# A change to a kernel

A Trainium2 kernel in raw Bass. Each change is traced through the code before it is run; then its result is given, and at the end why.

## The inputs

From the reference program:

~~~python
D_MODEL = 1024
BATCH = 1
SEQ = 1024
DEPTH = 1
DEC_BATCH = 8
DEC_SEQ = 1
PAST_LEN = 1024
PAGE_SIZE = 128
MIX_WIDTH = D_MODEL
HEAD_DIM = 64
CONV_A_WIDTH = MIX_WIDTH // 4
CONV_A_KERNEL = 31
H_DELTA = (3 * MIX_WIDTH) // (8 * HEAD_DIM)
H_FOX = (3 * MIX_WIDTH) // (8 * HEAD_DIM)
DELTA_WIDTH = H_DELTA * HEAD_DIM
FOX_WIDTH = H_FOX * HEAD_DIM
SHORT_CONV = 4
DELTA_CHUNK = 64
Q_BLOCK = 128
FORGET_BIAS_INIT = 2.0
D_FF = ((-(-8 * D_MODEL // 3) + 255) // 256) * 256
SPLITS = [
    CONV_A_WIDTH,
    2 * CONV_A_WIDTH,
    2 * CONV_A_WIDTH + 3 * DELTA_WIDTH,
    2 * CONV_A_WIDTH + 4 * DELTA_WIDTH,
    2 * CONV_A_WIDTH + 4 * DELTA_WIDTH + H_DELTA,
    2 * CONV_A_WIDTH + 4 * DELTA_WIDTH + 2 * H_DELTA,
    2 * CONV_A_WIDTH + 4 * DELTA_WIDTH + 2 * H_DELTA + 3 * FOX_WIDTH,
]
N_IN = SPLITS[-1] + H_FOX
kernel_name = 'hymba_conformer_gdn_fox_step'
~~~

The reference program's inputs, by name, type and shape:

~~~text
x_prompt: float32 [1, 1024, 1024]
x_sample: float32 [8, 1, 1024]
cache_k: float32 [1, 80, 128, 6, 64]
cache_v: float32 [1, 80, 128, 6, 64]
cache_logf: float32 [1, 80, 128, 6]
page_table: int32 [8, 8]
state_conv_a: float32 [1, 8, 30, 256]
state_conv_b: float32 [1, 8, 3, 1152]
state_delta: float32 [1, 8, 6, 64, 64]
w_in: float32 [1, 1024, 3218]
conv_a_w: float32 [1, 31, 256]
conv_a_b: float32 [1, 256]
ln_a_g: float32 [1, 256]
ln_a_b: float32 [1, 256]
conv_b_w: float32 [1, 4, 1152]
a_log: float32 [1, 6]
dt_bias: float32 [1, 6]
norm_b_g: float32 [1, 64]
f_bias: float32 [1, 6]
w_out: float32 [1, 1024, 1024]
g_pre_mix: float32 [1, 1024]
g_post_mix: float32 [1, 1024]
g_pre_ffn: float32 [1, 1024]
g_post_ffn: float32 [1, 1024]
w_gate: float32 [1, 1024, 2816]
w_up: float32 [1, 1024, 2816]
w_down: float32 [1, 2816, 1024]
~~~

## The kernel

This version passes the check below. Parts that the changes do not touch are left out, as marked.

~~~python
from contextlib import ExitStack
import concourse.bass as bass
import numpy as np
from concourse import mybir
F32 = mybir.dt.float32
F32R = mybir.dt.float32r
I32 = mybir.dt.int32
ALU = mybir.AluOpType
ACT = mybir.ActivationFunctionType
AX_X = mybir.AxisListType.X
P = 128
D = 1024
SEQ = 1024
NS = 8
T = SEQ + NS
KD = D // P
NG = 3
TG = T // NG
NT = 12
TT = T // NT
HD = 64
H = 6
PAIRS = H // 2
DW = H * HD
CA = 256
KA = 31
# ... lines 27 to 29 left out
NC = SEQ // P
PAGE = 128
NPAGE = 8
# ... lines 33 to 41 left out
T_A, T_GATE, T_QB, T_KB, T_VB, T_Z, T_QC, T_KC = 0, 2, 4, 7, 10, 13, 16, 19
# ... lines 43 to 46 left out
G_PRE_MIX, G_POST_MIX, G_PRE_FFN, G_POST_FFN, CONV_A_B, LN_G, LN_B, CONV_A_W = 0, 8, 16, 24, 32, 34, 36, 38
# ... lines 48 to 51 left out
O_CONST = BASE
O_VTOK = O_CONST + 16640
O_PROJ = O_VTOK + 9 * NV * 4 + 24
O_H = O_PROJ + NPROJ * T * 4
O_W = O_H + 2 * KD * T * 4
O_END = 229344
COLS = KD * T * 4
O_FOX = O_END - 3 * NS * NPAGE * H * 4 - 1024
# ... lines 60 to 72 left out
def semaphores(nc, ctx, *names):
    got = [nc.alloc_semaphore(n) for n in names]
    ctx.own.extend(got)
    return got
# ... lines 77 to 86 left out
    m.ident = put("ident", [P, P])
# ... lines 88 to 115 left out
    at = nc.alloc_sbuf_tensor_at
# ... lines 117 to 133 left out
    at = nc.alloc_sbuf_tensor_at
# ... lines 135 to 147 left out
    at = nc.alloc_sbuf_tensor_at
# ... lines 149 to 172 left out
        src = m.rows_dram[e, :, c].unsqueeze(0).broadcast_to([HD, 2, 2 * PAIRS * HD])
# ... lines 174 to 177 left out
class RowNorm:
    def __init__(self, nc, ctx, tag, off):
        at = nc.alloc_sbuf_tensor_at
        self.sums, self.mean, self.root, self.work = [
            at(f"{tag}_{t}", [P, NC + 1], F32, offset=off + n * 64) for n, t in enumerate(("sums", "mean", "root", "work"))]
        self.squared, self.with_eps, self.rooted, self.inverted, self.chain = semaphores(
            nc, ctx, *[f"{tag}_{n}" for n in ("squared", "with_eps", "rooted", "inverted", "chain")])
        self.steps = 0
    def square(self, act, src, junk, c, n):
        act.activation(junk, src, ACT.Square, accum_out=self.sums[0:n, c:c + 1]).then_inc(self.squared, 1)
    def take_root(self, act, batch, c, n, count=1):
        act.wait_ge(self.with_eps, batch + 1)
        act.activation(self.root[0:n, c:c + count], self.mean[0:n, c:c + count], ACT.Sqrt).then_inc(self.rooted, 1)
    def take_mean(self, dve, c, n, count=1, seen=None):
        dve.wait_ge(self.squared, c + count if seen is None else seen)
        dve.tensor_scalar(self.mean[0:n, c:c + count], self.sums[0:n, c:c + count], 1.0 / D, RMS_EPS, ALU.mult,
                          ALU.add).then_inc(self.with_eps, 1)
    def invert(self, dve, batch, c, n, count=1):
        r, w, mean = [t[0:n, c:c + count] for t in (self.root, self.work, self.mean)]
        def step(instruction):
            instruction.then_inc(self.chain, 1)
            self.steps += 1
            dve.wait_ge(self.chain, self.steps)
        dve.wait_ge(self.rooted, batch + 1)
        step(dve.reciprocal(r, r))
        if count == 1:
            step(dve.tensor_scalar(w, r, r, mean, ALU.mult, ALU.mult))
            step(dve.tensor_scalar(w, w, -0.5, 1.5, ALU.mult, ALU.add))
            dve.tensor_scalar(r, r, w, None, ALU.mult).then_inc(self.inverted, 1)
            return
        step(dve.tensor_tensor(w, r, r, ALU.mult))
        step(dve.tensor_tensor(w, w, mean, ALU.mult))
        step(dve.tensor_scalar(w, w, -0.5, 1.5, ALU.mult, ALU.add))
        dve.tensor_tensor(r, r, w, ALU.mult).then_inc(self.inverted, 1)
    def factor(self, c, n):
        return self.root[0:n, c:c + 1]
# ... lines 214 to 223 left out
def inverse_root(dve, step, small, rooted):
    dve.wait_ge(rooted, 1)
    step(dve.reciprocal(small[:, 1], small[:, 1]))
    step(dve.tensor_tensor(small[:, 2], small[:, 1], small[:, 1], ALU.mult))
    step(dve.tensor_tensor(small[:, 2], small[:, 2], small[:, 0], ALU.mult))
    step(dve.tensor_scalar(small[:, 2], small[:, 2], -0.5, 1.5, ALU.mult, ALU.add))
    return dve.tensor_tensor(small[:, 1], small[:, 1], small[:, 2], ALU.mult)
class WeightRing:
    def __init__(self, nc, ctx, tag, off):
        at = nc.alloc_sbuf_tensor_at
# ... lines 234 to 239 left out
        at = nc.alloc_sbuf_tensor_at
        tiles = NC + 1
        rows_of = lambda c: P if c < NC else NS
# ... lines 243 to 264 left out
        x_in = semaphores(nc, ctx, *[f"x_in{n}" for n in range(4)])
# ... lines 266 to 320 left out
                def square(c):
                    n = rows_of(c)
                    act.wait_ge(x_in[c % 4], 16 * (c // 4 + 1))
                    if c >= 3:
                        act.wait_ge(turned, c - 2)
                    norm.square(act, x[c % 4][0:n], xs[c % 3][0:n], c, n)
                    norm.take_root(act, c, c, n)
# ... lines 328 to 442 left out
def project_and_convolve(nc, m, h_hi, h_lo, begun):
    with Phase(nc) as ctx:
        at = nc.alloc_sbuf_tensor_at
# ... lines 446 to 467 left out
        of_tile = lambda t: O_PROJ + t * T * 4
        in_z = Place(of_tile(T_Z), of_tile(T_QC))
# ... lines 470 to 476 left out
        sa_rows = in_k("sa_rows", [4 * (KA - 1), 2, CA])
        tap_a = in_k("tap_a", [P, NS, KA - 1])
# ... lines 479 to 489 stand in the diff
        in_a.at = of_tile(T_A) + 4608
        own_scored = in_a("own_scored", [NS, DW])
        neg_c = in_a("neg_c", [P, H, NC])
        cum_rows = in_a("cum_rows", [H * NC, 3, P])
        root_a = at("pc_root_a", [NG * 32, TG], F32, offset=O_FOX + NS * NPAGE * H * 4)
        root_a_hl = at("pc_root_a_hl", [NG * 32, TG], F32R, offset=O_FOX + NS * NPAGE * H * 4)
        work_a = at("pc_work_a", [NG * 32, TG], F32, offset=in_a.at - 3 * P * 4)
# ... lines 497 to 514 left out
        u = pad[:, :, KA - 1:]
        sq_a = pad[:, :, 0:T]
# ... lines 517 to 528 stand in the diff
        k_stored = semaphores(nc, ctx, *[f"pc_k_stored{b0}" for b0 in range(2)])
        args, exps, ones, logs, gates_done, later_summed, own_done, k_own_stored, gates_stored, head_cut = semaphores(
            nc, ctx, *["gt_" + n for n in ("args", "exps", "ones", "logs", "done", "later_summed", "own_done", "k_own_stored", "stored", "head_cut")])
        cum_exps, beta_exp_done = semaphores(nc, ctx, "gt_cum_exps", "gt_beta_exp")
        (first_kept, first_argued, first_decayed, first_scaled, first_q_exp, first_qd, first_lower, first_qk, first_chosen,
         first_t_done) = semaphores(nc, ctx, *["d0_" + n for n in (
# ... lines 535 to 537 left out
        group = lambda g: slice(g * TG, (g + 1) * TG)
# ... lines 539 to 569 left out
        number = {what: n for n, what in enumerate(side_work)}
# ... lines 571 to 579 left out
        with nc.Block() as block:
            @block.sync
            def _(sp):
                for n in range(2):
                    sp.dma_start(sa_rows[:, n], m.state_conv_a[0, n * 4:(n + 1) * 4].rearrange(
                        "b w c -> (b w) c")).then_inc(states_in, 16)
                sp.dma_start(sb_rows[:], m.state_conv_b[0].rearrange("b w c -> (b w) c")).then_inc(states_in, 16)
                sp.dma_start(m.o_conv_a_s[0, :, 0:KA - 2], m.state_conv_a[0, :, 1:KA - 1]).then_inc(stored, 16)
                sp.dma_start(m.o_conv_b_s[0, :, 0:KB - 2], m.state_conv_b[0, :, 1:KB - 1]).then_inc(stored, 16)
                sp.dma_start(m.o_v_p[0, 0].rearrange("(c p) h d -> p c (h d)", p=P), m.vtok[:, 0:NC, 0:DW]).then_inc(
                    stored, 16)
# ... lines 591 to 596 stand in the diff
# ... lines 597 to 614 left out
            def _(pool):
# ... lines 616 to 630 left out
# ... lines 631 to 636 stand in the diff
                pool.wait_ge(filled, number["k_rows", 1, 0] + 1)
                wait_emptied(pool, number["cums",])
# ... lines 639 to 648 left out
                turned = m.d_tt0[:, 1]
# ... lines 650 to 655 left out
            def _(pe):
                def fill(n):
# ... lines 658 to 691 left out
                    elif kind == "b_rows":
                        g, = what
                        pe.wait_ge(b_raw, 3 * g + 3)
                        for j in range(3):
# ... lines 696 to 705 stand in the diff
                        for c in range(4):
                            last = pe.transpose(bank[:, c * P:(c + 1) * P],
                                                m.proj[:, T_KC + j, (4 * b0 + c) * P:(4 * b0 + c + 1) * P], m.ident[:])
                    elif kind == "mean":
                        g, = what
                        pe.wait_ge(a_conv, 2 * KA)
# ... lines 712 to 721 left out
                    elif kind == "a_spread":
                        g, = what
                        rows = slice(g * 32, (g + 1) * 32)
# ... lines 725 to 792 left out
            def _(act):
# ... lines 794 to 798 left out
                def take(s):
                    act.wait_ge(multiplied, s + 1)
                    t = order[s]
                    to, bank = grouped(u[:, t] if t < T_GATE else m.proj[:, t]), main[s % 2][:, :, 0:TG]
# ... lines 803 to 822 left out
                def out_rows(j, b0):
# ... lines 824 to 827 left out
# ... lines 828 to 835 stand in the diff
                        :, 4 * b0:4 * b0 + 4, j * P:(j + 1) * P], k_rows[b0][:]).then_inc(k_stored[b0], 16)
                def conv_rows(g):
                    bank = empty("b_rows", g)
                    act.copy(b_rows[:, g * DW:(g + 1) * DW], bank[0:KB - 1 + NS, 0:DW]).then_inc(emptied_act, 1)
# ... lines 840 to 852 left out
                for s in range(1, N):
# ... lines 854 to 870 left out
                    if s == 5:
                        act.wait_ge(gates_done, 1)
                        act.copy(a_rows[:], empty("a_rows")[0:KA - 1 + NS, 0:CA]).then_inc(emptied_act, 1)
                    if s - 1 in CONV:
                        silu(s - 1 - CONV[0])
                    if s == 8:
# ... lines 877 to 883 stand in the diff
                        act.wait_ge(sel_in, 16)
                        act.copy(sel_hl[:], sel_rows[:]).then_inc(sel_cut, 1)
                    if s == 13:
                        wait_emptied(act, number["b_rows", 2])
# ... lines 888 to 929 left out
            def _(dve):
# ... lines 931 to 978 left out
                def empty(*what):
                    n = number[what]
                    dve.wait_ge(filled, n + 1)
                    return side[n % 2]
                def sums(j):
                    bank = empty("sums", j)[0:NG * 32, 0:TG]
# ... lines 985 to 1000 stand in the diff
                    dve.scalar_tensor_tensor(out=part_of, in0=part_of, scalar=SCALE if j < 3 else 1.0,
                                             in1=empty("spread", j, g)[:, 0:TG], op0=ALU.mult, op1=ALU.mult).then_inc(
                                                 emptied_dve, 1)
# ... lines 1004 to 1032 left out
                for s in range(1, N):
# ... lines 1034 to 1081 left out
                    elif s == 4:
# ... lines 1083 to 1093 stand in the diff
                    elif s == 13:
# ... lines 1095 to 1120 left out
                    if s == 19:
# ... lines 1122 to 1124 left out
                        dve.wait_ge(a_rooted, 1)
                        step(dve.reciprocal(root_a[:], root_a[:]))
                        dve.tensor_scalar(work_a[:], sums_a, 1.0 / CA, LN_EPS, ALU.mult, ALU.add).then_inc(emptied_dve, 1)
                        wait_emptied(dve, number["a_sums",])
                        step(dve.tensor_tensor(work_a[:], work_a[:], root_a[:], ALU.mult))
# ... lines 1130 to 1136 stand in the diff
                        step(dve.tensor_tensor(own_scored[:], own_k_rows[:], m.fs_q_rows[:], ALU.mult))
# ... lines 1138 to 1156 left out
        at = nc.alloc_sbuf_tensor_at
# ... lines 1158 to 1184 left out
        rows = [m.first_rows, m.d_second_rows]
# ... lines 1186 to 1619 left out
        at = nc.alloc_sbuf_tensor_at
# ... lines 1621 to 1641 left out
        rows = put("rows", [P, DW])
# ... lines 1643 to 1659 left out
        small = put("small", [P, 3, (NC + 1) * H])
# ... lines 1661 to 1684 left out
        wide = lambda g: slice(g * 512, (g + 1) * 512)
# ... lines 1686 to 2247 left out
def mix_and_feed(nc, m):
    with Phase(nc) as ctx:
        at = nc.alloc_sbuf_tensor_at
        tiles = NC + 1
        chunk_at = (NC,) + tuple(range(NC))
        rows_of = lambda c: P if c < NC else NS
        tokens = lambda c: slice(c * P, c * P + rows_of(c))
        rows_at = lambda p: rows_of(chunk_at[p])
        tokens_at = lambda p: tokens(chunk_at[p])
        group = lambda g: slice(g * TG, (g + 1) * TG)
# ... lines 2258 to 2260 left out
        KH = KD // 2
        BLOCK = KH * TH * 4
        STAT = KH * P * 4
        near, next_to, mid, far = O_PROJ, O_PROJ + COLS, O_PROJ + 2 * COLS, O_H + COLS
        x = [at(f"mo_x{s}", [P, D], F32, offset=O_VTOK + s * 4096) for s in range(2)]
        mix_g = at("mo_mix_g", [P, D], F32, offset=O_VTOK + 8192)
        post = RowNorm(nc, ctx, "mo_post", O_VTOK + 12288)
        pre = RowNorm(nc, ctx, "mo_pre", O_VTOK + 12288 + 256)
# ... lines 2269 to 2271 left out
        buf = [at(f"mo_buf{s}", [P, D], F32, offset=mid + 8192 + s * 4096) for s in range(2)]
        h2 = at("h2", [P, KD, T], F32, offset=O_H)
        h2_lo = at("h2_lo", [P, KD, T], F32R, offset=O_H)
        o_hi, o_raw, o_lo, o_in, o_hi_cut, o_lo_cut = m.o_hi, m.o_raw, m.o_lo, m.o_in, m.o_hi_cut, m.o_lo_cut
        low, high = slice(0, KH), slice(KH, KD)
# ... lines 2277 to 2287 left out
        w_hi = [at(f"ff_w_hi{s}", [P, KH, P], F32R, offset=near + 2 * s * STAT) for s in range(4)]
        w_lo = [at(f"ff_w_lo{s}", [P, KH, P], F32R, offset=near + (2 * s + 1) * STAT) for s in range(4)]
        off = near + 8 * STAT + 8192
# ... lines 2291 to 2296 stand in the diff
        sums = [at(f"ff_sum{n}", [P, KH, P], F32, offset=mid + n * STAT) for n in range(4)]
# ... lines 2298 to 2332 left out
        ff_g = at("ff_g", [P, D], F32, offset=O_VTOK + 4096)
        ps = m.ps
        bank = lambda b: ps[:, b]
# ... lines 2336 to 2342 stand in the diff
        tasks = [(0, 1), (1, 1), (0, 2), (1, 2), (0, 6), (0, 7), (0, 5), (1, 7), (0, 4), (0, 3), (1, 6), (1, 5), (1, 4),
# ... lines 2344 to 2386 left out
        (mix_g_in, ff_g_in, y_hi_cut, y_lo_cut, mixed, scaled, x1_done, h_done, turned, h2_done,
         own_hi_cut, own_lo_cut, t13_done, tail_done, t2_done, t4_done, moving_hi, moving_lo, b22_lo_cut) = semaphores(
            nc, ctx, *["mo_" + n for n in (
                "mix_g_in", "ff_g_in", "y_hi_cut", "y_lo_cut", "mixed", "scaled", "x1_done",
                "h_done", "turned", "h2_done", "own_hi_cut", "own_lo_cut", "t13_done", "tail_done", "t2_done", "t4_done",
# ... lines 2392 to 2397 stand in the diff
         summed_dve, stored, t_summed, t_stored, s3_done, s2_done, s1_sum_done, s4_done, last_hi_cut, last_lo_cut, copied,
         u3_summed, c22_summed) = semaphores(
# ... lines 2400 to 2411 left out
        g2 = m.cols_a[:, G_PRE_FFN:G_PRE_FFN + KD]
# ... lines 2413 to 2430 left out
        with nc.Block() as block:
# ... lines 2432 to 2440 stand in the diff
                    for f in range(2):
# ... lines 2442 to 2472 left out
                    sp.dma_start(m_raw[s][:], m.ops_dram[OPERAND[j // pairs], k]).then_inc(step_in[s], 16)
# ... lines 2474 to 2493 stand in the diff
                    store_hidden(i - 1)
# ... lines 2495 to 2534 left out
            def _(pool):
# ... lines 2536 to 2559 left out
                def operand_sums(i):
# ... lines 2561 to 2568 left out
                    pool.wait_ge(t_summed, 4 * i + 1)
# ... lines 2570 to 2581 stand in the diff
                weight_sums(0, 1)
# ... lines 2583 to 2600 left out
            @block.scalar
# ... lines 2602 to 2615 stand in the diff
                    act.wait_ge(w_in[u % 2], 32 * (u // 2 + 1))
# ... lines 2617 to 2663 left out
                def square(t):
                    n = rows_of(end_order[t])
                    act.wait_ge(end_turned, t + 1)
                    if t >= 2:
                        act.wait_ge(end.squared, t - 1)
                    if t == LAST_TWO[1]:
                        act.wait_ge(end_scaled, t)
                    end.square(act, ps[0:n, end_banks(t)], halves(junk[t % 2][0:n]), end_order[t], n)
                def take_root(batch):
                    c0, count, _ = batches[batch]
                    end.take_root(act, batch, c0, P, count)
                cut_y(1)
                for k in m.o_first[1:]:
                    act.wait_ge(o_in[k], 16)
                    act.copy(o_hi[:, k], o_raw[k][:]).then_inc(o_hi_cut, 1)
# ... lines 2679 to 2709 stand in the diff
# ... lines 2710 to 2765 left out
            def _(dve):
                def cut_y(p):
# ... lines 2768 to 2770 left out
                    dve.tensor_tensor(y_lo[:, blocks, tokens_at(p)], m.yT[:, blocks, tokens_at(p)],
# ... lines 2772 to 2778 stand in the diff
                    c = chunk_at[p]
                    cols = slice(c * P, min((c + 1) * P, TH))
# ... lines 2781 to 2920 left out
                dve.memset(end.sums[:], 1.0).then_inc(sums_set, 1)
                dve.memset(end_eps[:], RMS_EPS).then_inc(sums_set, 1)
                cut_y(1)
                for n, k in enumerate(m.o_first[1:], 1):
# ... lines 2925 to 2959 stand in the diff
                dve.tensor_tensor(t2[:, :, tail], h2[:, high, other(tail)], h2[:, low, tail], ALU.subtract).then_inc(
# ... lines 2961 to 3034 left out
            def _(pe):
                def mix(p):
# ... lines 3037 to 3051 stand in the diff
                                part = slice(s * 512, (s + 1) * 512)
                                last = pe.matmul(into[:, part], a, b[:, part], start=(step == 0 and i == 0),
                                                 stop=(step == KD - 1 and i == 2))
# ... lines 3055 to 3076 stand in the diff
                            pe.wait_ge(c11_hidden, u // 2)
                    elif n == 2:
# ... lines 3079 to 3092 stand in the diff
                            pe.wait_ge(c21_done, u)
# ... lines 3094 to 3165 left out
                def end_turn(t):
# ... lines 3167 to 3175 left out
                    for k in range(KD):
# ... lines 3177 to 3186 stand in the diff
                product(3)
# ... lines 3188 to 3206 left out
def program(nc, m):
    at = nc.alloc_sbuf_tensor_at
    m.x1_dram = nc.dram_tensor("x1_rows", [T, D], F32).ap()
# ... lines 3210 to 3212 left out
    m.rows_dram = nc.dram_tensor("delta_rows", [2, 2, NC, 2 * PAIRS * HD], F32).ap()
# ... lines 3214 to 3234 left out
def tables():
# ... lines 3236 to 3255 left out
    t[11, :, HD + 2] = np.where(part == 0, 1, np.where(part == 16, -1, 0))
    t[11, :, HD + 3] = part == 16
# ... lines 3258 to 3267 stand in the diff
    (m.x_prompt, m.x_sample, m.cache_k, m.cache_v, m.cache_logf, m.page_table, m.state_conv_a, m.state_conv_b,
# ... lines 3269 to 3280 left out
def kernel(**inputs):
# ... lines 3282 to 3296 left out
    outs = [nc.dram_tensor(f"out_{i}_dram", shape, _mybir.dt.float32, kind="ExternalOutput").ap()
# ... lines 3298 to 3301 left out
~~~

## The check

Each version is built for the chip and then run in the instruction-level simulator with its race detector on. The run must end, and the outputs must be finite and agree with the reference within bounds. A version can fail by a data race, a semaphore race, a deadlock, NaN or inf, wrong values, a read of memory that it has not written, or a refusal by the build. The simulator fills memory that was never written with NaN and refuses most reads of bytes that still belong to an earlier tile.

## Change 1, to the kernel above

~~~diff
--- before.py
+++ after.py
@@ -479,11 +479,15 @@
         tap_b = in_k("tap_b", [P, 9, NS, KB - 1])
         sb_rows = at("pc_sb_rows", [NS * (KB - 1), 3 * DW], F32, offset=of_tile(T_KC))
         b_rows = at("pc_b_rows", [KB - 1 + NS, 3 * DW], F32, offset=of_tile(T_KC))
-        sel_rows = at("pc_sel_rows", [NG * 32, H, P], F32, offset=of_tile(T_KC) + 4608)
-        sel_hl = at("pc_sel_hl", [NG * 32, H, P], F32R, offset=of_tile(T_KC) + 4608)
-        small = at("pc_small", [NG * 32, 3, TG], F32, offset=of_tile(T_KC + 2))
-        inv_hl = at("pc_inv_hl", [NG * 32, TG], F32R, offset=of_tile(T_KC + 2) + TG * 4)
-        assert 4608 + H * P * 4 <= 2 * T * 4 and 4608 >= 3 * DW * 4 and 3 * TG * 4 <= T * 4
+        sel_rows = at("pc_sel_rows", [P, H, P], F32, offset=of_tile(T_A))
+        sel_hl = at("pc_sel_hl", [P, H, P], F32R, offset=of_tile(T_A))
+        inv_hl = at("pc_inv_hl", [P, T], F32R, offset=of_tile(T_KC) + 4608)
+        head_sum = at("pc_head_sum", [NG * 32, TG], F32, offset=of_tile(T_KC) + 8736)
+        head_inv = at("pc_head_inv", [NG * 32, TG], F32, offset=of_tile(T_KC) + 10112)
+        head_inv_hi = at("pc_head_inv_hi", [NG * 32, TG], F32R, offset=of_tile(T_KC) + 10112)
+        head_work = in_z("head_work", [NG * 32, TG])
+        assert H * P * 4 <= 4 * (2 * NS * (KA - 1) + NS * NPAGE * H) and 4608 >= 3 * DW * 4 and 4608 + T * 4 <= 8736
+        assert 10112 + TG * 4 <= 3 * T * 4
         in_a = Place(of_tile(T_A), of_tile(T_GATE))
         sa = in_a("sa", [P, 2, NS, KA - 1])
         later = in_a("later", [P, NS, NPAGE, H])
@@ -517,12 +521,12 @@
         main = [ctx.enter_context(nc.psum_tensor(f"pc_main{s}", [P, NG, 512], F32)) for s in range(2)]
         side = [ctx.enter_context(nc.psum_tensor(f"pc_side{s}", [P, 512], F32)) for s in range(2)]
         (w_hi, w_lo, multiplied, act_out, conv_links, b_conv, b_raw, silu_done, squared, u_done, zeroed, a_conv,
-         a_samples, b_samples, states_in, sum_rooted, sum_inverted, a_squared, a_rooted,
+         a_samples, b_samples, states_in, sum_rooted, a_squared, a_rooted,
          a_inverted, a_centred, a_scaled, filled, emptied_dve, emptied_act, chain, stored, a_stored, b_stored) = semaphores(
              nc, ctx, *["pc_" + n for n in (
                  "w_hi", "w_lo", "multiplied", "act_out", "conv_links", "b_conv", "b_raw", "silu_done", "squared", "u_done",
                  "zeroed", "a_conv", "a_samples", "b_samples", "states_in",
-                 "sum_rooted", "sum_inverted", "a_squared", "a_rooted", "a_inverted", "a_centred", "a_scaled",
+                 "sum_rooted", "a_squared", "a_rooted", "a_inverted", "a_centred", "a_scaled",
                  "filled", "emptied_dve", "emptied_act", "chain", "stored", "a_stored", "b_stored")])
         picks_set, sel_in, sel_cut, ones_cut, inv_cut = semaphores(
             nc, ctx, *["pc_" + n for n in ("picks_set", "sel_in", "sel_cut", "ones_cut", "inv_cut")])
@@ -591,6 +595,7 @@
                 sp.dma_start(m.o_v_s[0, :, 0].rearrange("b h d -> b (h d)"), m.vtok[0:NS, NC, 0:DW]).then_inc(
                     stored, 16)
                 sp.wait_ge(filled, number["sums", 5] + 1)
+                sp.wait_ge(a_samples, 2)
                 sp.dma_start(sel_rows[:], m.head_table).then_inc(sel_in, 16)
                 wait_emptied(sp, number["c_rows",])
                 sp.dma_start(m.c_dram[:], cum_rows[:, 0]).then_inc(m.c_stored, 16)
@@ -631,6 +636,8 @@
                 wait_emptied(pool, number["a_rows",])
                 pool.dma_start(m.o_conv_a_p[0, 0], a_rows[0:KA - 1]).then_inc(a_stored, 16)
                 pool.dma_start(m.o_conv_a_s[0, :, KA - 2], a_rows[KA - 1:KA - 1 + NS]).then_inc(a_stored, 16)
+                pool.wait_ge(filled, number["sums", 5] + 1)
+                pool.memset(inv_hl[:].bitcast(F32), 0.0).then_inc(zeroed, 1)
                 over_t = lambda v: v.unsqueeze(2).broadcast_to([P, 2 * PAIRS, HD])
                 over_n = lambda v: v.unsqueeze(1).broadcast_to([P, 2 * PAIRS, HD])
                 pool.wait_ge(m.rows_in[0], 32)
@@ -696,10 +703,9 @@
                             last = pe.transpose(bank[0:KB - 1 + NS, j * P:(j + 1) * P], raw_b[:, 3 * g + j], m.ident[:])
                     elif kind == "spread":
                         j, g = what
-                        rows = slice(g * 32, (g + 1) * 32)
                         pe.wait_ge(sel_cut, 1)
-                        pe.wait_ge(inv_cut, 1)
-                        last = pe.matmul(bank[:, 0:TG], sel_hl[rows, j], inv_hl[rows], start=True, stop=True)
+                        pe.wait_ge(inv_cut, NG)
+                        last = pe.matmul(bank[:, 0:TG], sel_hl[:, j], inv_hl[:, group(g)], start=True, stop=True)
                     elif kind == "k_rows":
                         j, b0 = what
                         wait_taken(pe, KEYS[j])
@@ -828,8 +834,7 @@
                     elif n == 0:
                         act.wait_ge(a_stored, 32)
                     else:
-                        act.wait_ge(a_samples, 2)
-                        act.wait_ge(filled, number["page_bias",] + 1)
+                        act.wait_ge(filled, number["spread", 5, NG - 1] + 1)
                     act.copy(k_rows[b0][:].rearrange("p c n -> p (c n)"), bank[:]).then_inc(emptied_act, 1)
                     wait_emptied(act, number["k_rows", j, b0])
                     act.dma_start(m.o_k_p[0, 0].rearrange("(c p) h d -> p c (h d)", p=P)[
@@ -877,7 +882,7 @@
                         act.copy(flat(m.fs_logf[:]), empty("page_bias")[:, 0:NS * NPAGE * H]).then_inc(emptied_act, 1)
                     if s == 11:
                         wait_emptied(act, number["sums", 5])
-                        act.activation(small[:, 1], small[:, 0], ACT.Sqrt).then_inc(sum_rooted, 1)
+                        act.activation(head_inv[:], head_sum[:], ACT.Sqrt).then_inc(sum_rooted, 1)
                     if s in (11, 12, 13):
                         conv_rows(s - 11)
                     if s == 12:
@@ -985,16 +990,23 @@
                     if j == 0:
                         dve.wait_ge(a_samples, 2)
                         dve.wait_ge(b_samples, 2)
-                        dve.tensor_scalar(small[:, 0], bank, 1e-6, None, ALU.add).then_inc(emptied_dve, 1)
+                        dve.tensor_scalar(head_sum[:], bank, 1e-6, None, ALU.add).then_inc(emptied_dve, 1)
                     else:
                         wait_emptied(dve, number["sums", j - 1])
-                        dve.tensor_tensor(small[:, 0], small[:, 0], bank, ALU.add).then_inc(emptied_dve, 1)
-                def high_low(value, work, to, sign):
+                        dve.tensor_tensor(head_sum[:], head_sum[:], bank, ALU.add).then_inc(emptied_dve, 1)
+                def invert(value, inverse, work):
+                    step(dve.reciprocal(inverse, inverse))
+                    step(dve.tensor_tensor(work, inverse, inverse, ALU.mult))
+                    step(dve.tensor_tensor(work, work, value, ALU.mult))
+                    step(dve.tensor_scalar(work, work, -0.5, 1.5, ALU.mult, ALU.add))
+                    step(dve.tensor_tensor(inverse, inverse, work, ALU.mult))
+                def high_low(value, work, high, sign, outs, signal):
                     signs = [m.hl_signs[0:NG * 32, n:n + 1] for n in (sign, sign + 1)]
                     step(dve.tensor_scalar(work, value, signs[1], None, ALU.mult))
-                    step(dve.tensor_copy(to, value))
-                    return dve.scalar_tensor_tensor(out=to, in0=to.bitcast(F32), scalar=signs[0], in1=work, op0=ALU.mult,
-                                                    op1=ALU.add)
+                    step(dve.tensor_copy(high, value))
+                    for rows, out in outs:
+                        dve.scalar_tensor_tensor(out=out, in0=high[rows].bitcast(F32), scalar=signs[0][rows],
+                                                 in1=work[rows], op0=ALU.mult, op1=ALU.add).then_inc(signal, 1)
                 def normalise(n):
                     j, g = divmod(n, NG)
                     part_of = m.proj[:, T_QB + j, group(g)]
@@ -1083,11 +1095,13 @@
                         tap_some(5)
                     elif s == 11:
                         tap_some(1)
-                        inverse_root(dve, step, small, sum_rooted).then_inc(sum_inverted, 1)
+                        dve.wait_ge(sum_rooted, 1)
+                        invert(head_sum[:], head_inv[:], head_work[:])
                         tap_some(2)
                     elif s == 12:
-                        dve.wait_ge(sum_inverted, 1)
-                        high_low(small[:, 1], small[:, 2], inv_hl[:], 0).then_inc(inv_cut, 1)
+                        dve.wait_ge(zeroed, 2)
+                        high_low(head_inv[:], head_work[:], head_inv_hi[:], 0, [
+                            (slice(g * 32, (g + 1) * 32), inv_hl[g * 32:(g + 1) * 32, group(g)]) for g in range(NG)], inv_cut)
                         tap_some(3)
                     elif 5 <= s <= 12:
                         tap_some(3)
@@ -1130,7 +1144,7 @@
                         step(dve.tensor_tensor(work_a[:], work_a[:], root_a[:], ALU.mult))
                         step(dve.tensor_scalar(work_a[:], work_a[:], -0.5, 1.5, ALU.mult, ALU.add))
                         step(dve.tensor_tensor(root_a[:], root_a[:], work_a[:], ALU.mult))
-                        high_low(root_a[:], work_a[:], root_a_hl[:], 2).then_inc(a_inverted, 1)
+                        high_low(root_a[:], work_a[:], root_a_hl[:], 2, [(slice(0, NG * 32), root_a_hl[:])], a_inverted)
                     if s == 20:
                         wait_emptied(dve, number["own_k",])
                         wait_emptied(dve, number["own_q",])
@@ -2291,6 +2305,10 @@
         quarter = [P, 2, TQ]
         s1 = [at(f"ff_s1_{s}", quarter, F32, offset=off + s * 2080) for s in range(2)]
         sample_rows = at("mo_sample_rows", [NS, D], F32, offset=off)
+        sample_x = at("mo_sample_x", [NS, D], F32, offset=near + 6 * STAT)
+        sample_junk = at("mo_sample_junk", [NS, D], F32, offset=near + 4 * STAT)
+        post_s = RowNorm(nc, ctx, "mo_post_s", O_VTOK + 12288 + 832)
+        pre_s = RowNorm(nc, ctx, "mo_pre_s", O_VTOK + 12288 + 832 + 256)
         u2 = at("ff_u2", quarter, F32, offset=off + 2 * 2080)
         u3 = at("ff_u3", quarter, F32, offset=off + 3 * 2080)
         assert off + 4 * 2080 <= next_to
@@ -2336,7 +2354,6 @@
         rows_banks = lambda p: slice(2, 4) if p % 2 == 0 else slice(0, 2)
         turn_banks = lambda p: slice(6, 8) if p % 2 == 0 and p < tiles - 1 else slice(4, 6)
         wide = lambda b, n: ps[0:n, b].rearrange("p b n -> p (b n)")
-        rows_out = lambda p: sample_rows[:] if p == 0 else wide(rows_banks(p), rows_at(p))
         halves = lambda t: t.rearrange("p (a n) -> p a n", a=2)
         columns = lambda b: ps[:, b].rearrange("p b (k t) -> p (b k) t", k=4)
         end_banks = lambda t: slice(4 + 2 * (t % 2), 6 + 2 * (t % 2))
@@ -2392,6 +2409,8 @@
                 "moving_hi", "moving_lo", "b22_lo_cut")])
         x_in = semaphores(nc, ctx, *[f"mo_x_in{s}" for s in range(2)])
         x1_stored = semaphores(nc, ctx, *[f"mo_x1_stored{s}" for s in range(2)])
+        s_taken, s_x_in, s_scaled, s_x1_done, s_x1_stored, s_h_done, s_turned, s_h2_done = semaphores(
+            nc, ctx, *["mo_s_" + n for n in ("taken", "x_in", "scaled", "x1_done", "x1_stored", "h_done", "turned", "h2_done")])
         early_summed = nc.alloc_semaphore("ff_early_summed")
         (sum_ready, w_hi_cut, w_lo_cut, multiplied, s1_done, u2_done, u3_done, c11_gated, c11_hidden, c22_done, c21_done,
          c12_done, gated, hidden, step_hi, step_lo, down_done, added, end_turned, end_scaled, sums_set, summed_pool,
@@ -2432,9 +2451,7 @@
             @block.sync
             def _(sp):
                 def load_x(p):
-                    c = chunk_at[p]
-                    src = m.x_prompt[0, c * P:(c + 1) * P] if c < NC else m.x_sample[:, 0]
-                    sp.dma_start(x[p % 2][0:rows_of(c)], src).then_inc(x_in[p % 2], 16)
+                    sp.dma_start(x[p % 2][:], m.x_prompt[0, tokens_at(p)]).then_inc(x_in[p % 2], 16)
                 def load_w(u):
                     if u >= 2:
                         sp.wait_ge(w_lo_cut, place[u - 2, 3] + 1)
@@ -2474,20 +2491,25 @@
                 for k in m.o_first[4:]:
                     sp.dma_start(o_raw[k][:], m.w_out[0, k * P:(k + 1) * P]).then_inc(o_in[k], 16)
                 sp.dma_start(mix_g[:], m.g_post_mix[0:1, :].to_broadcast([P, D])).then_inc(mix_g_in, 16)
-                load_x(0)
                 load_x(1)
+                sp.dma_start(sample_x[:], m.x_sample[:, 0]).then_inc(s_x_in, 16)
+                load_x(2)
                 load_w(0)
                 load_w(1)
-                for p in range(tiles):
-                    sp.wait_ge(x1_done, p + 1)
-                    sp.dma_start(m.x1_dram[tokens_at(p)], x[p % 2][0:rows_at(p)]).then_inc(x1_stored[p % 2], 16)
+                for p in range(1, tiles):
+                    sp.wait_ge(x1_done, p)
+                    sp.dma_start(m.x1_dram[tokens_at(p)], x[p % 2][:]).then_inc(x1_stored[p % 2], 16)
                     if p + 2 < tiles:
-                        sp.wait_ge(x1_stored[p % 2], 16 * (p // 2 + 1))
-                        sp.wait_ge(h_done, p + 1)
+                        sp.wait_ge(x1_stored[p % 2], 16 * ((p + 1) // 2))
+                        sp.wait_ge(h_done, p)
                         load_x(p + 2)
+                    if p == 2:
+                        sp.wait_ge(s_x1_done, 1)
+                        sp.dma_start(m.x1_dram[SEQ:T], sample_x[:]).then_inc(s_x1_stored, 16)
                 for s in range(2):
-                    sp.wait_ge(x1_stored[s], 16 * len(range(s, tiles, 2)))
-                sp.wait_ge(h_done, tiles)
+                    sp.wait_ge(x1_stored[s], 16 * (tiles // 2))
+                sp.wait_ge(s_x1_stored, 16)
+                sp.wait_ge(h_done, tiles - 1)
                 for i in range(1, pairs):
                     load_w(2 * i)
                     load_w(2 * i + 1)
@@ -2570,12 +2592,12 @@
                     pool.tensor_tensor(t2_sum, b22, t1, ALU.subtract).then_inc(t_summed, 1)
                     pool.wait_ge(t_summed, 4 * i + 3)
                     pool.tensor_tensor(t4, t2_sum, b21, ALU.subtract).then_inc(t_summed, 1)
-                pool.wait_ge(h2_done, 7)
+                pool.wait_ge(h2_done, 6)
                 pool.wait_ge(own_lo_cut, 5)
                 low_differences(0)
-                pool.wait_ge(mixed, tiles)
+                pool.wait_ge(mixed, tiles - 1)
                 weight_sums(0, 0)
-                pool.wait_ge(h2_done, 8)
+                pool.wait_ge(h2_done, 7)
                 pool.wait_ge(w_in[1], 32)
                 pool.tensor_tensor(early_sum[:], raw[1][:, 0, low], raw[1][:, 1, low], ALU.subtract).then_inc(early_summed, 1)
                 low_differences(1)
@@ -2602,14 +2624,14 @@
             def _(act):
                 def cut_y(p):
                     n = rows_at(p)
-                    if p >= 2:
-                        act.wait_ge(mixed, p - 1)
+                    if p >= 3:
+                        act.wait_ge(mixed, p - 2)
                     blocks = slice(KD - 1, KD) if p == 1 else slice(0, KD)
                     act.copy(y_hi[p % 2][:, blocks, 0:n], m.yT[:, blocks, tokens_at(p)]).then_inc(y_hi_cut, 1)
                 def cut_own(p):
                     c = chunk_at[p]
                     cols = slice(c * P, min((c + 1) * P, TH))
-                    act.wait_ge(h2_done, p + 1)
+                    act.wait_ge(h2_done, p)
                     act.copy(own_hi[:, :, cols], h2[:, :, cols]).then_inc(own_hi_cut, 1)
                 def cut_w(q):
                     u, n = tasks[q]
@@ -2679,31 +2701,41 @@
                     if k == m.o_early[-1]:
                         for g in range(4):
                             last = act.copy(sample_rows[:, g * 256:(g + 1) * 256], ps[g * 32:g * 32 + NS, 3, 0:256])
-                        last.then_inc(mixed, 1)
+                        last.then_inc(s_taken, 1)
                 cut_y(2)
-                for p in range(tiles):
-                    n = rows_at(p)
-                    act.wait_ge(mixed, p + 1)
-                    post.square(act, rows_out(p), buf[p % 2][0:n], p, n)
-                    post.take_root(act, p, p, n)
-                    if 3 <= p + 2 < tiles:
+                act.wait_ge(s_taken, 1)
+                post_s.square(act, sample_rows[:], sample_junk[:], 0, NS)
+                post_s.take_root(act, 0, 0, NS)
+                for p in range(1, tiles):
+                    q = p - 1
+                    act.wait_ge(mixed, p)
+                    post.square(act, wide(rows_banks(p), P), buf[p % 2][:], q, P)
+                    post.take_root(act, q, q, P)
+                    if p + 2 < tiles:
                         cut_y(p + 2)
+                    if p == 2:
+                        act.wait_ge(s_x1_done, 1)
+                        pre_s.square(act, sample_x[:], sample_junk[:], 0, NS)
+                        pre_s.take_root(act, 0, 0, NS)
+                    if p == 3:
+                        act.wait_ge(pre_s.inverted, 1)
+                        act.mul(sample_rows[:], sample_x[:], pre_s.factor(0, NS)).then_inc(s_h_done, 1)
                     if p == tiles - 1:
                         keep_first(0)
-                    act.wait_ge(x1_done, p + 1)
-                    pre.square(act, x[p % 2][0:n], buf[p % 2][0:n], p, n)
-                    pre.take_root(act, p, p, n)
+                    act.wait_ge(x1_done, p)
+                    pre.square(act, x[p % 2][:], buf[p % 2][:], q, P)
+                    pre.take_root(act, q, q, P)
                     if p == tiles - 1:
                         keep_first(1)
-                    act.wait_ge(pre.inverted, p + 1)
-                    act.mul(buf[p % 2][0:n], x[p % 2][0:n], pre.factor(p, n)).then_inc(h_done, 1)
+                    act.wait_ge(pre.inverted, p)
+                    act.mul(buf[p % 2][:], x[p % 2][:], pre.factor(q, P)).then_inc(h_done, 1)
                     if 2 <= p <= 6:
                         cut_own(p - 1)
                     if p in (4, 5, 6, 7):
                         cut_w(p - 4)
                 cut_w(4)
                 act.wait_ge(t2_done, 1)
-                act.wait_ge(mixed, tiles)
+                act.wait_ge(mixed, tiles - 1)
                 moving_part(t2_hi[:, :, early], t2[:, :, early])
                 act.wait_ge(t13_done, 4)
                 moving_part(t3_hi[:, :, early], h2[:, low, other(early)])
@@ -2772,7 +2804,7 @@
                                       y_hi[p % 2][:, blocks, 0:n].bitcast(F32), ALU.subtract).then_inc(y_lo_cut, 1)
                 def turn(p):
                     n = rows_at(p)
-                    dve.wait_ge(turned, p + 1)
+                    dve.wait_ge(turned, p)
                     dve.tensor_tensor(h2[:, :, tokens_at(p)], columns(turn_banks(p))[:, :, 0:n],
                                       g2.unsqueeze(2).broadcast_to([P, KD, n]), ALU.mult).then_inc(h2_done, 1)
                 def cut_own(p):
@@ -2925,35 +2957,53 @@
                     dve.wait_ge(o_hi_cut, n + 1)
                     dve.tensor_tensor(o_lo[k][:], o_raw[k][:], o_hi[:, k].bitcast(F32), ALU.subtract).then_inc(o_lo_cut, 1)
                 cut_y(2)
+                post_s.take_mean(dve, 0, NS)
+                post_s.invert(dve, 0, 0, NS)
                 dve.wait_ge(mix_g_in, 16)
-                for p in range(tiles):
-                    n = rows_at(p)
-                    post.take_mean(dve, p, n)
-                    post.invert(dve, p, p, n)
-                    dve.wait_ge(post.inverted, p + 1)
-                    dve.scalar_tensor_tensor(out=buf[p % 2][0:n], in0=rows_out(p), scalar=post.factor(p, n),
-                                             in1=mix_g[0:n], op0=ALU.mult, op1=ALU.mult).then_inc(scaled, 1)
-                    dve.wait_ge(scaled, p + 1)
-                    dve.wait_ge(x_in[p % 2], 16 * (p // 2 + 1))
-                    dve.tensor_tensor(x[p % 2][0:n], x[p % 2][0:n], buf[p % 2][0:n], ALU.add).then_inc(x1_done, 1)
-                    if p >= 1:
+                for p in range(1, tiles):
+                    q = p - 1
+                    post.take_mean(dve, q, P)
+                    post.invert(dve, q, q, P)
+                    dve.wait_ge(post.inverted, p)
+                    dve.scalar_tensor_tensor(out=buf[p % 2][:], in0=wide(rows_banks(p), P), scalar=post.factor(q, P),
+                                             in1=mix_g[:], op0=ALU.mult, op1=ALU.mult).then_inc(scaled, 1)
+                    dve.wait_ge(scaled, p)
+                    dve.wait_ge(x_in[p % 2], 16 * ((p + 1) // 2))
+                    dve.tensor_tensor(x[p % 2][:], x[p % 2][:], buf[p % 2][:], ALU.add).then_inc(x1_done, 1)
+                    if p == 2:
+                        pre_s.take_mean(dve, 0, NS)
+                    if p >= 2:
                         turn(p - 1)
-                    if 3 <= p + 2 < tiles:
+                    if p == 4:
+                        dve.wait_ge(s_turned, 1)
+                        dve.tensor_tensor(h2[:, :, SEQ:T], columns(slice(6, 8))[:, :, 0:NS],
+                                          g2.unsqueeze(2).broadcast_to([P, KD, NS]), ALU.mult).then_inc(s_h2_done, 1)
+                    if p + 2 < tiles:
                         cut_y(p + 2)
-                    pre.take_mean(dve, p, n)
-                    pre.invert(dve, p, p, n)
+                    pre.take_mean(dve, q, P)
+                    pre.invert(dve, q, q, P)
+                    if p == 1:
+                        dve.wait_ge(post_s.inverted, 1)
+                        dve.scalar_tensor_tensor(out=sample_rows[:], in0=sample_rows[:], scalar=post_s.factor(0, NS),
+                                                 in1=mix_g[0:NS], op0=ALU.mult, op1=ALU.mult).then_inc(s_scaled, 1)
+                        dve.wait_ge(s_scaled, 1)
+                        dve.wait_ge(s_x_in, 16)
+                        dve.tensor_tensor(sample_x[:], sample_x[:], sample_rows[:], ALU.add).then_inc(s_x1_done, 1)
+                    if p == 2:
+                        pre_s.invert(dve, 0, 0, NS)
                     if 2 <= p <= 6:
                         cut_own(p - 1)
                     if p in (4, 5, 6, 7):
                         cut_w(p - 4)
                 dve.wait_ge(t13_done, 3)
-                dve.wait_ge(mixed, tiles)
+                dve.wait_ge(mixed, tiles - 1)
                 dve.tensor_tensor(t2[:, :, early], h2[:, high, other(early)], h2[:, low, early], ALU.subtract).then_inc(
                     t2_done, 1)
                 cut_w(4)
                 turn(tiles - 1)
                 moving_part(1, t2_lo[:, :, early], t2[:, :, early], t2_hi[:, :, early])
-                dve.wait_ge(h2_done, tiles)
+                dve.wait_ge(h2_done, tiles - 1)
+                dve.wait_ge(s_h2_done, 1)
                 dve.tensor_tensor(h2[:, low, tail], h2[:, low, other(tail)], h2[:, low, tail], ALU.subtract).then_inc(
                     tail_done, 1)
                 dve.wait_ge(tail_done, 1)
@@ -3037,15 +3087,16 @@
                     n = rows_at(p)
                     if p >= 2:
                         pe.wait_ge(y_lo_cut, p)
-                    if p >= 2:
-                        pe.wait_ge(scaled, p - 1)
+                    if p == 2:
+                        pe.wait_ge(s_taken, 1)
+                    elif p >= 3:
+                        pe.wait_ge(scaled, p - 2)
                     into = wide(rows_banks(p), n)
                     for step, k in enumerate(m.o_first):
                         if p == 1:
                             pe.wait_ge(o_lo_cut, step + 1)
                         if p == 1 and step == KD - 1:
                             pe.wait_ge(y_lo_cut, 1)
-                            pe.wait_ge(mixed, 1)
                         hi, lo = y_hi[p % 2][:, k, 0:n], y_lo[:, k, tokens_at(p)]
                         for i, (a, b) in enumerate(((hi, o_hi[:, k]), (hi, o_lo[k][:]), (lo, o_hi[:, k]))):
                             for s in range(2):
@@ -3055,22 +3106,31 @@
                     last.then_inc(mixed, 1)
                 def turn(p):
                     n = rows_at(p)
-                    pe.wait_ge(h_done, p + 1)
+                    pe.wait_ge(h_done, p)
                     if p == tiles - 1:
-                        pe.wait_ge(h2_done, p)
-                    elif p >= 2:
                         pe.wait_ge(h2_done, p - 1)
+                    elif p >= 3:
+                        pe.wait_ge(h2_done, p - 2)
+                    if p == 4:
+                        pe.wait_ge(s_h2_done, 1)
                     for k in range(KD):
                         last = pe.transpose(columns(turn_banks(p))[:, k, 0:n], buf[p % 2][0:n, k * P:(k + 1) * P],
                                             m.ident[0:n, 0:n])
                     last.then_inc(turned, 1)
+                def turn_samples():
+                    pe.wait_ge(s_h_done, 1)
+                    pe.wait_ge(h2_done, 2)
+                    for k in range(KD):
+                        last = pe.transpose(columns(slice(6, 8))[:, k, 0:NS], sample_rows[:, k * P:(k + 1) * P],
+                                            m.ident[0:NS, 0:NS])
+                    last.then_inc(s_turned, 1)
                 def wait_banks(u, n):
                     if n == 1:
                         if u == 0:
-                            pe.wait_ge(scaled, tiles - 1)
+                            pe.wait_ge(scaled, tiles - 2)
                             pe.wait_ge(own_lo_cut, 5)
                         elif u == 1:
-                            pe.wait_ge(h2_done, tiles - 2)
+                            pe.wait_ge(h2_done, tiles - 3)
                         elif u == 2 or u % 2 == 1:
                             pe.wait_ge(c11_gated, (u + 1) // 2)
                         else:
@@ -3079,14 +3139,14 @@
                         pe.wait_ge(s1_done, u + 1)
                     elif n == 6:
                         if u == 0:
-                            pe.wait_ge(scaled, tiles)
+                            pe.wait_ge(scaled, tiles - 1)
                         elif u <= 2:
                             pe.wait_ge(c21_done, u)
                         else:
                             pe.wait_ge(u2_done, u)
                     elif n == 7:
                         if u == 0:
-                            pe.wait_ge(h2_done, tiles)
+                            pe.wait_ge(h2_done, tiles - 1)
                         elif u <= 2:
                             pe.wait_ge(u2_done, u)
                         else:
@@ -3177,10 +3237,12 @@
                         last = pe.transpose(ps[0:n, end_banks(t)].rearrange("p b n -> p (b n)")[:, k * P:(k + 1) * P],
                                             acc[:, k, tokens(c)], m.ident[:])
                     last.then_inc(end_turned, 1)
-                for p in range(tiles):
-                    if p >= 1:
-                        mix(p)
+                for p in range(1, tiles):
+                    mix(p)
+                    if p >= 2:
                         turn(p - 1)
+                    if p == 4:
+                        turn_samples()
                 for q in range(3):
                     product(q)
                 turn(tiles - 1)
@@ -3258,10 +3320,10 @@
     t[10, :, HD:] = np.where(n >= j, 0, NEG)
     return t
 def head_table():
-    t = np.zeros((NG * 32, H, P), np.float32)
+    t = np.zeros((P, H, P), np.float32)
     for j in range(H):
         for e in range(2):
-            t[2 * j + e::16, j, e * HD:(e + 1) * HD] = 1
+            t[2 * j + e:NG * 32:16, j, e * HD:(e + 1) * HD] = 1
     return t
 def build(nc, ins, outs):
     m = Mem()
~~~

### Trace

1. Hunks in order.
- T_KC/T_A layout: `sel_rows`/`sel_hl` become [P,H,P] at T_A; `inv_hl` becomes [P,T] at T_KC+4608; `head_sum`, `head_inv`, `head_inv_hi` are new in T_KC; `head_work` is new in Z.
- `sum_inverted` is dropped. SP waits `a_samples` before the `sel_rows` DMA. Pool zeroes `inv_hl` (`zeroed`).
- Spread contracts over 128 rows and waits `inv_cut` for NG. The second `k_rows` buffer waits for the last spread.
- `high_low` and `invert` are rewritten; the `root_a` call follows.
- Mix: samples leave the `p` loop and get `sample_x`, `sample_junk`, `post_s`, `pre_s` and eight `s_` semaphores. All `mixed`, `scaled`, `x1_done`, `h_done`, `turned`, `h2_done` counts fall by one. `turn_samples` uses banks 6 and 7.
- `head_table` gets 128 rows.

2. Space in T_KC. T=1032 and TG=344, so three tiles are 12384 B. `inv_hl` covers 4608..8736, `head_sum` 8736..10112, `head_inv` 10112..11488. `sel_rows` needs 3072 B, below the 3456 B of `sa` plus `later`. These fit. Where `in_z` places `head_work`, and which take overwrites it, is left out.

3. Does the 128-row spread give the same sum? Block g of `inv_hl` is nonzero only in rows 32g..32g+31, columns `group(g)`; the memset zeroes the rest. The table has ones in rows 2j+e+16m below 96, so each group contributes its two rows, and rows 96..127 are 0·0. The sum is unchanged.

4. Order on `inv_hl`. Pool memsets after `filled` for sums 5; DVE waits `zeroed` 2, then three `scalar_tensor_tensor` writes each raise `inv_cut`; PE waits 3. Input, scalar and output all start at partition 32g, so quadrants agree. The earlier count of `zeroed` is left out; 2 fits one earlier memset. `high` aliases `head_inv` exactly, and `work` is taken before the copy, with `step` waits between.

5. `sel_rows` over `sa` and `later`. SP waits `a_samples` 2 and `filled` for sums 5. The page-bias copy is ACT's at s==8, before s==11; the side order itself is left out. `k_rows[1]` now waits for the last spread, which follows `sel_cut`, `sel_in` and so `a_samples`. The removed wait is carried by that chain.

6. Counts in the new loop. p=1: `mixed` 1, `scaled` 1, `x_in[1]` 16, `x1_done` 1, `h_done` 1. p=2: `x_in[0]` 16·(3//2)=16. p=4: 32. p=8: 16·(9//2)=64, four stores per slot, matching `16 * (tiles // 2)`. `mix(3)` waits `scaled` 1, the last reader of banks 0,1. `mix(2)` waits `s_taken`, which frees bank 3. These agree.

7. `buf[1]` at p=3: can ACT's junk write meet PE's `turn(1)` read? PE issues mix2, turn1, mix3; matmuls complete in program order, and ACT waits `mixed` 3, so turn1 is finished.

8. Sample chain. ACT waits `s_taken`, squares into `sample_junk`; DVE's `post_s.take_mean` and `invert` alternate with `take_root`. At DVE p=1 the tail scales `sample_rows`, waits `s_scaled` and `s_x_in`, adds into `sample_x`, and raises `s_x1_done`. ACT at p=2 squares it after its post root; DVE's `pre_s.take_mean` comes after `x1_done` 2, so neither engine waits on something behind itself. At p=3 ACT waits `pre_s.inverted` (raised at the end of DVE p=2) and writes `sample_rows`. No cycle here.

9. Banks 6,7. `turn(2)` fills them; DVE reads them, `h2_done` 2; `turn_samples` waits that after `turn(3)`, which uses banks 4,5. DVE at p=4 does turn(3), then waits `s_turned`. `turn(4)` waits `s_h2_done`. `turn(8)` uses banks 4,5 and waits `h2_done` 7. No bank conflict. `h2_done` 5 and above follows `s_h2_done` on DVE, so tail readers are covered.

10. Who else owns `sample_junk` and `sample_x`? STAT = 4·128·4 = 2048. `sample_junk` at near+4·STAT is `w_hi[2]` and `w_lo[2]`; `sample_x` at near+6·STAT, 4096 B, is `w_hi[3]` and `w_lo[3]` on partitions 0..7. `if p in (4, 5, 6, 7): cut_w(p - 4)` fills four tasks on both ACT and DVE by p=7, and there are four slots. The slot index itself is left out; a ring of four puts task 3 into slot 3 at p=7.

11. `sample_junk`: ACT's last write is the p=2 square, and DVE has waited `pre_s.squared`; ordered before p=6.

12. `sample_x`: readers are ACT's square and mul, DVE's add, and the SP DMA at p==2, `sp.dma_start(m.x1_dram[SEQ:T], sample_x[:]).then_inc(s_x1_stored, 16)`. ACT's w_hi[3] write follows its own reads. DVE's w_lo[3] write follows ACT's mul through `s_h_done`, PE and `s_turned`. What orders these writes after the DMA's read? The only wait is `sp.wait_ge(s_x1_stored, 16)`, after the SP loop. Only `load_w(2)` and later follow it.

13. Is there another chain? Task 3 is `(1, 2)`, so u=1, and its `act.wait_ge(w_in[u % 2], 32 * (u // 2 + 1))` needs 32 from `load_w(1)`, issued before the SP loop. SP's trips 3 to 6 issue loads without waiting `s_x1_stored`; ACT and DVE at p=7 depend on `x_in`, `mixed` and `h_done`. The name is new, so no unchanged hidden line of `cut_w` can wait on it.

14. Could queue order close it? The Trainium skill's DMA page says that within one queue of one engine a later completion means an earlier descriptor has finished reading. That would make stale data on the chip unlikely, since later x loads span every engine. The same page names the completion semaphore as the author's ordering, and calls sharing a queue no substitute. A detector that follows semaphores sees a DMA read and two engine writes unordered.

15. The remaining boundary: the first use of near+4·STAT onward is earlier than before, by the `sample_x` load at phase start; what occupied it is left out. Wrong values are not expected from steps 3 to 9. The one fault on printed lines is the unordered `sample_x` store against the slot-3 weight cuts. The forecast is a data race, with doubt over whether queue order is credited and over the hidden slot index.

Verdict before the run: it fails with a data race (chance of passing: 38 in 100).

### Result

The version passed the check. It also gave the right result on a Trainium2 chip.

## Why change 1 passed

A near version deadlocked:

~~~text
DeadlockException: Deadlock detected!
simulate(): machine quiescent with 45 timeline(s) still parked — deadlock:
  core 0 I-11802: parked on SemWait { wait: SyncWait { sync_type: semaphore, id: 149, ant_name: Some("mo_h_done"), wait_mode: sem_ge_imm, wait_value: Some(2), wait_reg: None }, receive_overhead_ns: 0 }
  core 0 I-12261: parked on SemWait { wait: SyncWait { sync_type: semaphore, id: 151, ant_name: Some("mo_h2_done"), wait_mode: sem_ge_imm, wait_value: Some(6), wait_reg: None }, receive_overhead_ns: 8 }
[cut]
~~~

From that version to this one:

~~~diff
--- before.py
+++ after.py
@@ -2971,4 +2971,6 @@
                     dve.wait_ge(x_in[p % 2], 16 * ((p + 1) // 2))
                     dve.tensor_tensor(x[p % 2][:], x[p % 2][:], buf[p % 2][:], ALU.add).then_inc(x1_done, 1)
+                    if p == 2:
+                        pre_s.take_mean(dve, 0, NS)
                     if p >= 2:
                         turn(p - 1)
@@ -2989,5 +2991,4 @@
                         dve.tensor_tensor(sample_x[:], sample_x[:], sample_rows[:], ALU.add).then_inc(s_x1_done, 1)
                     if p == 2:
-                        pre_s.take_mean(dve, 0, NS)
                         pre_s.invert(dve, 0, 0, NS)
                     if 2 <= p <= 6:
~~~

The easiest break is in the ACT/DVE alternation at p == 2. ACT runs `pre_s.square`, then `pre_s.take_root`, which waits `self.with_eps` for 1, and only afterwards the prompt block's `pre.square`. DVE's `pre.take_mean(dve, q, P)` with q = 1 waits `pre.squared` for 2, which that later square supplies.

The line that keeps it right is `pre_s.take_mean(dve, 0, NS)` directly after the add that raises `x1_done`: it raises `with_eps` before DVE meets `pre.take_mean`. The rule comes from the code: both streams run in order, so an increment must not stand behind a wait that needs its consumer to advance past its own wait for that increment.

The near version put the call after `pre.invert(dve, q, q, P)`. ACT then waited for `with_eps`, DVE for `pre.squared`, each behind the other. The printed message shows only downstream waiters. `mo_h_done` at 2 is an ACT increment that never came; both PE's `turn(2)` and SP's trip 2 wait for it. `mo_h2_done` at 6 is the wait in `pool.wait_ge(h2_done, 6)`. The two parked engines of the cycle are likely in the cut part.

The trace in hindsight. Steps 13 to 15 went wrong; step 12's facts hold, since `sp.wait_ge(s_x1_stored, 16)` is the only printed wait on the store's own semaphore. Step 13 noted that "SP's trips 3 to 6 issue loads without waiting `s_x1_stored`" and took that as no order. `load_x(5)` is issued at SP's p = 3, behind the `sample_x` store on the same queue. DVE's p = 5 waits `x_in[1]` for 48, its completion, and ACT follows through `x1_done`, both before the cuts at p = 7. The Trainium skill's DMA page says a later completed descriptor means earlier ones on that engine's queue have finished reading. The 8-row store uses engines that the 128-row load also uses. Only a read had to end, so step 14's "no substitute" misapplied a warning about reading bytes an earlier DMA wrote. Whether the detector credits this order is not shown.

Step 8 concluded "No cycle here" correctly, but never set `pre.take_mean`'s wait for 2 against ACT's order, which is the closing argument.

To carry over. When a side chain is woven into a loop where two engines alternate, list each engine's waits and increments in order and check that each increment stands ahead of any wait needing its consumer to advance past its own wait for that increment. For overwriting an SBUF source of a store, check whether a later awaited DMA on the same queue covers all the store's engines.
